# A change to a kernel

A Trainium2 kernel in raw Bass. Each change is traced through the code before it is run; then its result is given, and at the end why.

## The inputs

From the reference program:

~~~python
D_MODEL = 2048
BATCH = 1
SEQ = 256
DEPTH = 2
DEC_BATCH = 8
DEC_SEQ = 4
PAST_LEN = 2048
PAGE_SIZE = 128
N_MIXERS = 2
HEAD_SIZE = 64
N_HEADS = D_MODEL // HEAD_SIZE
DECAY_LORA = max(32, int(round(D_MODEL ** 0.5 * 1.8 / 32)) * 32)
AAA_LORA = max(32, int(round(D_MODEL ** 0.5 * 1.8 / 32)) * 32)
MV_LORA = max(32, int(round(D_MODEL ** 0.5 * 1.3 / 32)) * 32)
GATE_LORA = max(32, int(round(D_MODEL ** 0.8 * 0.6 / 32)) * 32)
GN_EPS = 64e-5
LN_EPS = 1e-5
POOL_WINDOWS = (2, 4, 8, 16)
POOL_GROUPS = len(POOL_WINDOWS)
POOL_GROUP_WIDTH = D_MODEL // POOL_GROUPS
POOL_BUF = max(POOL_WINDOWS) - 1
D_FF = int(math.ceil(8 * D_MODEL / 3 / 256)) * 256
ALPHA = (2 * DEPTH) ** 0.25
BETA = (8 * DEPTH) ** -0.25
N_RWKV = (DEPTH + N_MIXERS - 1) // N_MIXERS
N_POOL = DEPTH // N_MIXERS
kernel_name = "rwkv7_pool_interleaved_deepnorm_step"
_drawn_inputs = setup_inputs
def setup_inputs(seed: int = 0) -> dict:
    key = jax.random.key(seed)
    ks = iter(jax.random.split(key, 40))
    nrm = lambda shape, s: jax.random.normal(next(ks), shape, jnp.float32) * s
    D, H, N = D_MODEL, N_HEADS, HEAD_SIZE
    G, W = POOL_GROUPS, POOL_GROUP_WIDTH
    nv = max(N_RWKV - 1, 1)
    return {
        "x_prompt": nrm((BATCH, SEQ, D), 1.0),
        "x_sample": nrm((DEC_BATCH, DEC_SEQ, D), 1.0),
        "state_wkv": nrm((N_RWKV, DEC_BATCH, H, N, N), 0.3),
        "state_shift": nrm((N_RWKV, DEC_BATCH, D), 1.0),
        "state_pool": nrm((N_POOL, DEC_BATCH, POOL_BUF, D), 1.0),
        "ln_g": 1.0 + nrm((DEPTH, 2, D), 0.05),
        "ln_b": nrm((DEPTH, 2, D), 0.02),
        "rw_mu": jax.random.uniform(next(ks), (N_RWKV, 6, D), jnp.float32),
        "rw_wr": nrm((N_RWKV, D, D), D ** -0.5),
        "rw_wk": nrm((N_RWKV, D, D), D ** -0.5),
        "rw_wv": nrm((N_RWKV, D, D), D ** -0.5),
        "rw_wo": nrm((N_RWKV, D, D), D ** -0.5 * BETA),
        "rw_w0": jax.random.uniform(next(ks), (N_RWKV, D), jnp.float32, -3.0, 1.0),
        "rw_w1": nrm((N_RWKV, D, DECAY_LORA), D ** -0.5),
        "rw_w2": nrm((N_RWKV, DECAY_LORA, D), 0.1 * DECAY_LORA ** -0.5),
        "rw_a0": nrm((N_RWKV, D), 0.1),
        "rw_a1": nrm((N_RWKV, D, AAA_LORA), D ** -0.5),
        "rw_a2": nrm((N_RWKV, AAA_LORA, D), 0.3 * AAA_LORA ** -0.5),
        "rw_v0": nrm((nv, D), 0.1),
        "rw_v1": nrm((nv, D, MV_LORA), D ** -0.5),
        "rw_v2": nrm((nv, MV_LORA, D), 0.3 * MV_LORA ** -0.5),
        "rw_g1": nrm((N_RWKV, D, GATE_LORA), D ** -0.5),
        "rw_g2": nrm((N_RWKV, GATE_LORA, D), GATE_LORA ** -0.5),
        "rw_kk": 0.85 + nrm((N_RWKV, D), 0.05),
        "rw_ka": 1.0 + nrm((N_RWKV, D), 0.05),
        "rw_rk": nrm((N_RWKV, H, N), 0.1),
        "rw_gn_g": 1.0 + nrm((N_RWKV, D), 0.05),
        "rw_gn_b": nrm((N_RWKV, D), 0.02),
        "pool_w": nrm((N_POOL, G, W, W), W ** -0.5 * BETA),
        "pool_scale": 1.0 + nrm((N_POOL, D), 0.1),
        "ffn_w_in": nrm((DEPTH, D, 2 * D_FF), D ** -0.5),
        "ffn_w_down": nrm((DEPTH, D_FF, D), D_FF ** -0.5 * BETA),
    }
def setup_inputs(seed=0):
    import zlib
    import numpy as np
    out = dict(_drawn_inputs(seed))
    spreads = {}
    factors = {'rw_w1': 5.821, 'rw_w2': 5.273, 'rw_kk': 12.206, 'rw_gn_g': 5.953, 'rw_gn_b': 21.806}
    for name, (base, spread) in spreads.items():
        noise = np.random.default_rng([zlib.crc32(name.encode()), seed]).standard_normal(out[name].shape)
        drawn = base * np.exp(spread * noise) if base else spread * noise
        out[name] = jnp.asarray(drawn.astype(out[name].dtype))
    for name, factor in factors.items():
        out[name] = (out[name] * factor).astype(out[name].dtype)
    return out
~~~

## The kernel

This version passes the check below. Parts that the changes do not touch are left out, as marked.

~~~python
from contextlib import ExitStack
import numpy as np
import concourse.bass as bass
from concourse import mybir
F32 = mybir.dt.float32
F32R = mybir.dt.float32r
ACT = mybir.ActivationFunctionType
ALU = mybir.AluOpType
D = 2048
SEQ = 256
NSEQ, NSTEP = 8, 4
NS = NSEQ * NSTEP
T = SEQ + NS
# ... lines 14 to 16 left out
P = 128
KC = D // P
FC = FF // P
HG = FC // 2
# ... lines 21 to 23 left out
BUF = 15
ALPHA = 4.0 ** 0.25
# ... lines 26 to 28 left out
CH = 64
SLAB = dict(first=4, ffn0=24, pool=176, ffn1=180)
OUT = dict(first=0, o=20, ffn0=36, pool=156, ffn1=172)
FFN_SLABS, FFN_OUTS = 76, 60
# ... lines 33 to 36 left out
BESIDE = {1: "w", 2: "w", 3: "w", 4: "w", 5: "a", 6: "a", 7: "a", 8: "a", 9: "g", 10: "g", 11: "g", 12: "g", 14: "k",
# ... lines 38 to 45 left out
MU_ROW = dict(r=0, w=1, k=2, v=3, a=4, g=5)
PCOL = dict(w0=96, a0=112, k_k=128, k_a=144, r_k=160, gn_g=176, gn_b=192, scale=208, ln_g=256, ln_b=320)
def shape_constants():
# ... lines 49 to 52 left out
    perm = np.concatenate([c.astype(np.float32) for c in cols], 1)
# ... lines 54 to 59 left out
    notstart = np.ones(T)
    notstart[0:SEQ:CH] = 0
    notstart[SEQ::NSTEP] = 0
    half = lambda m: np.tile(m, (2, 1))
    ci, cj = np.arange(CH)[:, None], np.arange(CH)[None, :]
    wkv = [same & (i < j), same & (i <= j), half(ci < cj)] + [half(level(CH, m)) for m in (2, 4, 8, 16, 32)]
    wkv += [half(level(CH, 1).T), half(np.eye(CH))]
    wkv += [np.tile(s4 & up, (4, 1)), np.tile(s4 & upi, (4, 1)), np.tile(level(NS, 1).T, (4, 1)),
            np.tile(level(NS, 2), (4, 1)), np.tile(np.eye(NS), (4, 1)),
            np.tile(t4[:, None] // NSTEP == np.arange(NSEQ)[None, :], (4, 1)), np.tile(notstart, (P, 1))]
    wkv = np.concatenate([c.astype(np.float32) for c in wkv], 1)
    inv = np.ones((4, 16), np.float32)
# ... lines 72 to 78 stand in the diff
        self.eng, self.sem, self.per, self.i, self.n = eng, sem, per, 0, 0
    def turn(self, i):
        assert self.per == 0 or self.n in (0, self.per), self.n
        self.i, self.n = i, 0
    def __call__(self, ins):
        self.n += 1
        ins.then_inc(self.sem, 1)
        self.eng.wait_ge(self.sem, self.i * self.per + self.n)
def build(nc, x_prompt, x_sample, state_wkv, state_shift, state_pool, ln_g, ln_b, rw_mu, rw_wr, rw_wk, rw_wv,
          rw_wo, rw_w0, rw_w1, rw_w2, rw_a0, rw_a1, rw_a2, rw_g1, rw_g2, rw_kk, rw_ka, rw_rk, rw_gn_g, rw_gn_b,
          pool_w, pool_scale, ffn_w_in, ffn_w_down, c_perm, c_wkv, c_inv,
          y_prompt, y_sample, wkv_p, shift_p, pool_p, wkv_s, shift_s, pool_s):
    ctx = ExitStack()
    with ctx:
        base = (nc.sbuf_base + 31) // 32 * 32
        place = {}
        def at(name, shape, dt, offset):
            n = 4
            for s in shape[1:]:
                n *= s
            place[name] = (offset, offset + n)
            return nc.alloc_sbuf_tensor_at(name, shape, dt, offset=base + offset)
        def after(name):
            return place[name][1]
        def sem(name):
            return ctx.enter_context(nc.semaphore(name))
        RAW = at("RAW", [P, 4, 2048], F32, 0)
        WH = at("WH", [P, 2, 2048], F32R, after("RAW"))
        WL = at("WL", [P, 2, 2048], F32R, after("WH"))
        X = at("X", [P, KC, T + 1], F32, after("WL"))
        XPS = at("XPS", [P, KC, NS], F32, after("X"))
        PAR = at("PAR", [P, 3 * P], F32, after("XPS"))
        OMU = at("OMU", [P, 96], F32, after("PAR"))
        CP = at("CP", [P, 4 * P], F32, after("OMU"))
        TM = at("TM", [P, 2, T], F32, after("CP"))
        LHH = at("LHH", [P, 4, T], F32R, after("TM"))
        LHL = at("LHL", [P, 4, T], F32R, after("LHH"))
        MH = [None, None]
        ML = [None, None]
        MH[0] = at("MH0", [P, KC, T], F32R, after("LHL"))
        ML[0] = at("ML0", [P, KC, T], F32R, after("MH0"))
        MH[1] = at("MH1", [P, KC, T], F32R, after("ML0"))
        ML[1] = at("ML1", [P, KC, T], F32R, after("MH1"))
        R = at("R", [P, KC, T], F32, after("ML1"))
# ... lines 123 to 166 left out
        for b in range(2):
            z = Tiles()
            t = {n: ring(f"{n}_{b}", shape) for n, shape in TILES.items()}
            t |= {n: at(f"{n}_{b}", shape, F32, place[f"{o}_{b}"][0]) for n, (o, shape) in SHARED.items()}
# ... lines 171 to 177 left out
            pairs.append(z)
        hid = place["MH1"][0]
        HH = at("HH", [P, HG, T], F32R, hid)
        HL = at("HL", [P, HG, T], F32R, after("HH"))
        assert after("HL") <= after("XX")
# ... lines 183 to 197 stand in the diff
        SUM = at("SUM", [P, T], F32, place["LHH"][0])
        IDN = CP[:, 0:P]
        AVG = CP[:, P:2 * P]
        HEADS = CP[:, 2 * P:3 * P]
        HEADAVG = CP[:, 3 * P:4 * P]
# ... lines 203 to 225 left out
        def par(name, c):
            return PAR[:, bass.ds(PCOL[name] + c, 1)]
# ... lines 228 to 242 left out
        row_ready = sem("row_ready")
        out_free = sem("out_free")
# ... lines 245 to 267 left out
        hl_ready = sem("hl_ready")
# ... lines 269 to 351 left out
        def evicted(n):
            kind, at = OUTPUTS[n]
            return {"gate": (yg_ready, at + 1), "early": (early_ready, at + 1),
                    "late": (out_free, 4 + OUT["o"] + at + 1)}[kind]
        OUTPUTS = [("gate", c) for c in range(12)] + [("early", m) for m in range(KC)] + [("gate", c) for c in range(12, 16)]
# ... lines 357 to 363 stand in the diff
        @block.sync
        def _(sp):
            sp.dma_start(CP[:, :], c_perm).then_inc(const_in, 16)
            for b in range(4):
                cols = slice(b * 512, (b + 1) * 512)
                sp.dma_start(XROW[:, b, 0:2, :], x_prompt[0][:, cols].rearrange("(a p) n -> p a n", p=P))\
                  .then_inc(xrow_in[b], 16)
                sp.dma_start(XROW[0:NS, b, 2, :], x_sample.rearrange("b t d -> (b t) d")[:, cols])\
                  .then_inc(xrow_in[b], 16)
                sp.dma_start(XROW[NS:NS + NSEQ, b, 2, :], state_shift[0][:, cols]).then_inc(xrow_in[b], 16)
# ... lines 374 to 376 left out
            for n, name in enumerate(FIRST):
# ... lines 378 to 385 left out
                if n == 3:
                    sp.wait_ge(x_ready, KC)
                    sp.dma_start(XKEEP, X[:, :, 1:T + 1]).then_inc(xkept, 16)
# ... lines 389 to 403 left out
            sp.wait_ge(slab_used, 2 + SLAB["ffn0"])
# ... lines 405 to 438 left out
                                 RAW[:, j, 0:HH2 * P].rearrange("p (k m) -> p k m", k=HH2),
                                 w_down[r0:r0 + HH2 * P, bass.ds((2 * i + j // 2) * P, P)]
                                 .rearrange("(k p) m -> p k m", p=P))
            ffn(0)
            for j in range(4):
# ... lines 444 to 450 stand in the diff
            pool.sem_inc(x_bank_free, 6)
            for j in range(4):
                pool.sem_inc(raw_landed[j], 16)
            pool.sem_inc(hi_ready, SLAB["first"])
            pool.sem_inc(lo_ready, SLAB["first"] + 4)
            pool.sem_inc(slab_used, SLAB["first"] + 2)
            pool.sem_inc(out_free, 4)
            pool.sem_inc(hl_ready, 2)
            pool.sem_inc(pc_lo, 3)
            pool.sem_inc(pc_used, 3)
            for z in pairs:
                for steps in (z.pe, z.dve, z.act, z.npe, z.ndve, z.nact, z.dpe, z.ddve, z.dact):
                    pool.sem_inc(steps.sem, steps.n)
                pool.sem_inc(z.store_done, 1)
# ... lines 465 to 473 left out
            pool.dma_start(shift_p[0], x_prompt[0, SEQ - 1:SEQ, :]).then_inc(stores, 16)
            pool.dma_start(shift_s[0], x_sample[:, NSTEP - 1, :]).then_inc(stores, 16)
            pool.dma_start(pool_s[0][:, 0:BUF - NSTEP, :], state_pool[0][:, NSTEP:BUF, :]).then_inc(stores, 16)
# ... lines 477 to 483 left out
            def results(z, i, more):
# ... lines 485 to 502 left out
                pool.sem_inc(z.store_done, 1)
            pool.wait_ge(slab_used, 2 + SLAB["ffn0"])
# ... lines 505 to 507 left out
            states(pairs[1], 0)
            with pool.Fori(0, KC // 2 - 1) as i:
                for z in pairs:
                    results(z, i, True)
            for z in pairs:
                results(z, KC // 2 - 1, False)
# ... lines 514 to 520 stand in the diff
                        if k:
# ... lines 522 to 555 stand in the diff
                pool.dma_start(y_prompt[0].rearrange("(a p) d -> p a d", p=P)[:, :, cs], YROW[:, 0:2, cs])\
                    .then_inc(final_stores, 16)
                pool.dma_start(y_sample.rearrange("b t d -> (b t) d")[:, cs], YROW[0:NS, 2, cs])\
                    .then_inc(final_stores, 16)
            pool.wait_ge(final_stores, 16 * 8)
        @block.tensor
        def _(pe):
# ... lines 563 to 568 left out
            def take_bank(o):
                pe.wait_ge(out_free, o + 1)
# ... lines 571 to 623 left out
            def pair(z, p, i, part, done):
# ... lines 625 to 636 left out
                if part == DENSE:
                    def ready(steps, step, turn=0):
# ... lines 639 to 857 left out
            pe.wait_ge(out_free, 4 + len(FIRST))
            weave("D" * PHASES[DENSE], pair, (0, 0, DENSE))
            pe.wait_ge(wkv_const, 16)
            def units():
# ... lines 862 to 868 left out
                for e, (kind, m, a) in enumerate(UNITS):
# ... lines 870 to 889 left out
                    for k in range(4):
                        ins = three(bank[n % 2][:, 0:T], PH[slot][:, k * P:(k + 1) * P], PL[slot][:, k * P:(k + 1) * P],
                                    MH[0][:, k0 + k, :], ML[0][:, k0 + k, :], first and k == 0, last and k == 3)
                    ins.then_inc(pc_used, 1)
                    if last:
                        n += 1
                    yield
            out = units()
            turns("pe", pair, out)
# ... lines 899 to 906 stand in the diff
                        ins = pe.matmul(PS[5][:, 0:T], AVG, SQ[:, c, :], start=c == 0, stop=c == KC - 1)
                ins.then_inc(ln["var"], 1)
            def ffn(layer, lnk):
                for g in range(2):
                    s0 = SLAB[f"ffn{layer}"] + g * FFN_SLABS
                    o0 = OUT[f"ffn{layer}"] + g * FFN_OUTS
                    def up(j, k):
                        return three(PS[j][:, 0:T], WH[:, j % 2, k * P:(k + 1) * P], WL[:, j % 2, k * P:(k + 1) * P],
                                     MH[0][:, k, :], ML[0][:, k, :], k == 0, k == KC - 1)
# ... lines 916 to 921 left out
                    if g == 0:
                        take_slab(s0 + 1)
                        take_bank(o0 + 1)
                        for k in range(KC):
                            pe.wait_ge(ln["lo"], HALVED[lnk] + k + 1)
# ... lines 927 to 938 left out
                    def outputs(i, js):
                        for j in js:
                            c = 4 * i + j // 2
                            take_slab(s1 + 8 * i + j)
                            if j % 2 == 0:
                                take_bank(o1 + c)
                            for k in range(HH2):
                                kk = (j % 2) * HH2 + k
                                if kk == HG - 1 and isinstance(i, int):
                                    pe.wait_ge(hl_ready, hidden_before + HG)
                                ins = three(PS[j // 2][:, 0:T], WH[:, j % 2, k * P:(k + 1) * P],
                                            WL[:, j % 2, k * P:(k + 1) * P], HH[:, kk, :], HL[:, kk, :],
                                            kk == 0, kk == HG - 1)
                            ins.then_inc(slab_used, 1)
                    outputs(0, range(8))
                    with pe.Fori(1, KC // 4) as i:
                        outputs(i, range(8))
# ... lines 956 to 977 stand in the diff
                take_slab(SLAB["pool"] + j)
                for m in range(4):
                    o = OUT["pool"] + 4 * j + m
                    take_bank(o)
                    for k in range(4):
                        c = k * 512 + m * P
                        ins = three(PS[m][:, 0:T], WH[:, j % 2, c:c + P], WL[:, j % 2, c:c + P],
# ... lines 985 to 990 stand in the diff
            for q in range(4):
                pe.wait_ge(ln["done"], 3 * KC + 4 * q + 4)
                for a, n in enumerate((P, P, NS)):
                    z = 3 * q + a
                    if z >= 2:
                        pe.wait_ge(yrow_ready, z - 1)
                    for c in range(4):
                        ins = pe.transpose(PS[6 + z % 2][0:n, c * P:(c + 1) * P],
                                           X[:, 4 * q + c, 1 + a * P:1 + a * P + n], IDN)
                    ins.then_inc(yt["T"], 1)
        @block.scalar
        def _(act):
            def hi(q, j, s, n=2048, rows=P):
                act.wait_ge(raw_landed[j], 16 * (q + 1))
                act.wait_ge(slab_used, s + 1)
                act.activation(WH[0:rows, j % 2, 0:n], RAW[0:rows, j, 0:n], ACT.Copy).then_inc(hi_ready, 1)
            def mix_hi(name, c):
# ... lines 1008 to 1012 left out
                act.activation(MH[m][:, c, :], mixed, ACT.Copy).then_inc(mixhi_ready, 1)
            for c in range(KC):
                act.wait_ge(x_turned, c + 1)
                act.activation(X[:, c, 1:T + 1], PS[c % 6][:, 0:T], ACT.Copy).then_inc(x_ready, 1)
            act.wait_ge(omu_ready, 1)
            widths = [KC * DL if name in ("w", "a") else 2048 for name in FIRST]
            def first_hi(n):
                s = SLAB["first"] + n
                if n == 2:
                    act.wait_ge(raw_landed[s % 4], 16 * (s // 4 + 1))
                    act.activation(RH[:, :], RAW[:, s % 4, :], ACT.Copy).then_inc(hi_ready, 1)
                    return
                hi(s // 4, s % 4, s, widths[n])
            def low_rank(j, n, rows, f):
                act.wait_ge(slab_used, SLAB["first"] + 2 + n + 1)
                if j >= 2:
                    act.wait_ge(lhl_ready, j - 1)
                act.activation(R[0:rows, 14 + j % 2, :], PS[n % 4][0:rows, 0:T], f).then_inc(lh_ready, 1)
                act.wait_ge(lh_ready, j + 1)
                act.activation(LHH[0:rows, j, :], R[0:rows, 14 + j % 2, :], ACT.Copy).then_inc(lhh_ready, 1)
# ... lines 1033 to 1038 left out
            for n, name in enumerate(FIRST):
# ... lines 1040 to 1048 left out
                else:
                    c = int(name[1:])
                    act.wait_ge(slab_used, SLAB["first"] + 2 + max(n, 2 if n else 0) + 1)
                    if c >= 14:
                        act.wait_ge(lhl_ready, 4)
                    act.activation(R[:, c, :], PS[n % 4][:, 0:T], ACT.Copy).then_inc(out_free, 1)
# ... lines 1055 to 1057 left out
            def unit_hi(e):
                if e < len(UNITS):
# ... lines 1060 to 1062 left out
                    act.activation(PH[slot][:, :], PR[slot][:, :], ACT.Copy).then_inc(pc_hi, 1)
            def piece_hi(p, j):
# ... lines 1065 to 1073 left out
                act.activation(PH[slot][0:rows, 0:n], PR[slot][0:rows, 0:n], ACT.Copy).then_inc(pc_hi, 1)
# ... lines 1075 to 1192 left out
            def last_mix(c):
                if c % 4 == 0:
                    act.wait_ge(*place_given("v", c))
                act.activation(MIXV[:, c, :], X[:, c, 1:T + 1], ACT.Copy,
                               scale=OMU[:, MU_ROW["v"] * KC + c:MU_ROW["v"] * KC + c + 1]).then_inc(tm_ready, 1)
# ... lines 1198 to 1211 left out
            def units():
                unit_hi(2)
                n = 0
                for e in range(len(UNITS) + 1):
                    unit_hi(e + AHEAD)
                    if e:
                        kind, m, a = UNITS[e - 1]
                        if kind == "gate":
                            for c in range(2 * m, 2 * m + 2):
                                act.wait_ge(yg_ready, c + 1)
                                act.activation(MH[0][:, c, :], R[:, c, :], ACT.Copy).then_inc(ygh_ready, 1)
                        if kind == "early" and a == EARLY - 1:
                            act.wait_ge(pc_used, 3 + ALL + e)
                            act.activation(OP[:, m, :], (D0, D1)[m % 2][:, 0:T], ACT.Copy).then_inc(early_ready, 1)
# ... lines 1226 to 1233 left out
            def layer_norm(k, halves):
                for q in range(4):
                    act.wait_ge(ln["cen"], 4 * k + q + 1)
                    if q == 0:
                        act.activation(LNS[:, 1, 0:1], IDN[:, 0:1], ACT.Sqrt)
                    act.activation(SQ[:, 4 * q:4 * q + 4, :], X[:, 4 * q:4 * q + 4, 1:T + 1], ACT.Square)\
                       .then_inc(ln["sq"], 1)
                act.wait_ge(ln["var"], k + 1)
                act.activation(LNS[:, 0, :], PS[5][:, 0:T], ACT.Copy, bias=LN_EPS).then_inc(ln["sd"], 1)
                act.wait_ge(ln["sd"], 2 * k + 1)
                act.activation(LNS[:, 0, :], LNS[:, 0, :], ACT.Sqrt).then_inc(ln["sd"], 1)
                with act.Fori(0, KC) as c:
                    act.wait_ge(ln["scaled"], k * KC + c + 1)
                    xc = X[:, bass.ds(c, 1), 1:T + 1].rearrange("p a t -> p (a t)")
                    if halves:
                        act.activation(MH[0][:, bass.ds(c, 1), :].rearrange("p a t -> p (a t)"), xc, ACT.Identity,
                                       bias=par("ln_b", k * KC + c))
                    act.activation(xc, xc, ACT.Identity, bias=par("ln_b", k * KC + c)).then_inc(ln["done"], 1)
            def ffn(layer, n_after):
                for g in range(2):
                    s0 = SLAB[f"ffn{layer}"] + g * FFN_SLABS
                    o0 = OUT[f"ffn{layer}"] + g * FFN_OUTS
                    def up(i, last):
                        for j in range(4):
                            hi(s0 // 4 + i + (j + 2) // 4, (j + 2) % 4, s0 + 4 * i + j + 2,
                               HH2 * P if last and j >= 2 else 2048)
                            if j % 2:
# ... lines 1261 to 1265 left out
                                act.activation(TM[:, b, :], PS[j - 1][:, 0:T], ACT.Sigmoid).then_inc(sg_ready, 1)
                                act.wait_ge(hid_ready, n + 1)
                                act.activation(HH[:, bass.ds(hc, 1), :].rearrange("p a t -> p (a t)"), TM[:, b, :],
                                               ACT.Copy).then_inc(hh_ready, 1)
# ... lines 1270 to 1273 left out
                    with act.Fori(0, KC // 2 - 1) as i:
                        for j in range(4):
                            hi(s1 // 4 + i + (j + 2) // 4, (j + 2) % 4, s1 + 4 * i + j + 2, HH2 * P)
                    for j in range(4):
                        i = KC // 2 - 1
                        if j >= 2 and g == 1 and n_after == 0:
                            continue
                        hi(s1 // 4 + i + (j + 2) // 4, (j + 2) % 4, s1 + 4 * i + j + 2, HH2 * P if j < 2 else 2048)
# ... lines 1282 to 1317 stand in the diff
                dve.wait_ge(hi_ready, s + 1)
                dve.tensor_tensor(WL[0:rows, j % 2, 0:n], RAW[0:rows, j, 0:n], WH[0:rows, j % 2, 0:n].bitcast(F32),
                                  ALU.subtract).then_inc(lo_ready, 1)
            def mix(name, c):
                row = MU_ROW[name] * KC + c
                if MIX[name] * KC + c >= 2:
                    dve.wait_ge(mixlo_ready, MIX[name] * KC + c - 1)
                dve.scalar_tensor_tensor(out=TM[:, c % 2, :], in0=XX[:, c, :], scalar=PAR[:, row:row + 1],
                                         in1=X[:, c, 1:T + 1], op0=ALU.mult, op1=ALU.add).then_inc(mt_ready, 1)
# ... lines 1327 to 1332 left out
            dve.memset(X[:, :, 0:1], 0.0).then_inc(edge_ready, 1)
            dve.wait_ge(edge_ready, 1)
            for c in range(KC):
# ... lines 1336 to 1347 left out
                if c == 11:
                    dve.wait_ge(par_turned, 1)
                    dve.tensor_copy(PAR[:, 0:P + 96], PS[7][:, 0:P + 96])
                    dve.tensor_copy(PAR[:, 256:384], PS[7][:, 256:384]).then_inc(par_ready, 1)
                    dve.wait_ge(par_ready, 1)
                    dve.tensor_scalar(OMU[:, :], PAR[:, 0:96], -1.0, 1.0, ALU.mult, ALU.add).then_inc(omu_ready, 1)
# ... lines 1354 to 1363 left out
            def low_rank(j, rows):
                dve.wait_ge(lhh_ready, j + 1)
                dve.tensor_tensor(LHL[0:rows, j, :], R[0:rows, 14 + j % 2, :], LHH[0:rows, j, :].bitcast(F32),
                                  ALU.subtract).then_inc(lhl_ready, 1)
                dve.sem_inc(out_free, 1)
# ... lines 1369 to 1377 left out
            for n, name in enumerate(FIRST):
                if n in BESIDE:
                    m = BESIDE[n]
                    c0 = 4 * (n - min(q for q in BESIDE if BESIDE[q] == m))
# ... lines 1382 to 1400 left out
            def piece_lo(p, j):
# ... lines 1402 to 1408 left out
                dve.tensor_tensor(PL[slot][0:rows, 0:n], PR[slot][0:rows, 0:n], PH[slot][0:rows, 0:n].bitcast(F32),
                                  ALU.subtract).then_inc(pc_lo, 1)
            def pair(z, p, i, part, done):
# ... lines 1412 to 1414 left out
                def link(ins, step):
                    z.dve.done(ins, step)
                    await_step(z.dve, step)
                def norm(step):
# ... lines 1419 to 1425 left out
                    if step == "cen":
                        dve.wait_ge(z.npe.sem, z.npe.value("mean", done))
# ... lines 1428 to 1434 left out
                        z.ndve.done(dve.tensor_tensor(y, y, z.BON, ALU.add), "done")
                if part == DENSE:
                    slots = {0: 2, 1: 3, 2: 4, 3: 5, 4: 6, 6: 7, 7: 8, 8: 9, 9: 10}
                    for ph in range(PHASES[DENSE]):
                        if ph in slots:
                            piece_lo(p, slots[ph])
                        if ph == 9:
                            await_step(z.dact, "root")
                            z.ddve.done(dve.reciprocal(z.YT, z.YT), "inv")
                            await_step(z.ddve, "inv")
# ... lines 1445 to 1573 left out
            def last_mix(c):
# ... lines 1575 to 1579 left out
                dve.scalar_tensor_tensor(out=to[:, SEQ:T], in0=XPS[:, c, :], scalar=mu, in1=to[:, SEQ:T],
                                         op0=ALU.mult, op1=ALU.add).then_inc(mt_ready, 1)
# ... lines 1582 to 1592 left out
            def units():
# ... lines 1594 to 1598 left out
                for e in range(len(UNITS) + 2):
# ... lines 1600 to 1604 left out
                    if 0 < e <= len(UNITS):
# ... lines 1606 to 1609 left out
                                dve.wait_ge(z.ndve.sem, z.ndve.value("done", c // 2))
# ... lines 1611 to 1616 left out
                        if kind == "late":
                            dve.wait_ge(pc_used, 3 + ALL + e)
                            dve.tensor_tensor(X[:, m, 1:T + 1], X[:, m, 1:T + 1], (D0, D1)[m % 2][:, 0:T], ALU.add)\
                               .then_inc(out_free, 1)
                    unit_lo(e + AHEAD)
                    b = e - (len(UNITS) - KC)
                    if 0 <= b < 4:
                        cs = slice(4 * b, 4 * b + 4)
# ... lines 1625 to 1627 left out
                        dve.scalar_tensor_tensor(out=X[:, cs, 1:T + 1], in0=X[:, cs, 1:T + 1], scalar=ALPHA,
                                                 in1=OP[:, cs, :], op0=ALU.mult, op1=ALU.add).then_inc(added, 1)
                        dve.wait_ge(added, b + 1)
                    yield
            out = units()
            turns("dve", pair, out)
            for z in pairs:
                dve.wait_ge(z.ndve.sem, z.ndve.value("done", KC // 2 - 1))
# ... lines 1636 to 1651 stand in the diff
                dve.wait_ge(ln["cen"], 4 * k + 4)
                def scaled(c):
                    dve.scalar_tensor_tensor(out=xcur(c), in0=xcur(c), scalar=par("ln_g", k * KC + c),
                                             in1=LNS[:, 1, :], op0=ALU.mult, op1=ALU.mult).then_inc(ln["scaled"], 1)
                def low(c):
                    dve.wait_ge(ln["done"], k * KC + c + 1)
                    dve.tensor_tensor(one(ML[0], c), xcur(c), one(MH[0], c).bitcast(F32), ALU.subtract)\
                       .then_inc(ln["lo"], 1)
                if not halves:
                    with dve.Fori(0, KC) as c:
                        scaled(c)
                    return
                for c in range(3):
                    scaled(c)
                with dve.Fori(0, KC - 3) as c:
                    scaled(c + 3)
                    low(c)
                for c in range(KC - 3, KC):
                    low(c)
            def ffn(layer, n_after):
                for g in range(2):
                    s0 = SLAB[f"ffn{layer}"] + g * FFN_SLABS
                    o0 = OUT[f"ffn{layer}"] + g * FFN_OUTS
                    def up(i, last):
                        for j in range(4):
                            lo(s0 + 4 * i + j + 2, (j + 2) % 4, HH2 * P if last and j >= 2 else 2048)
                            if j % 2:
# ... lines 1679 to 1688 left out
                                dve.sem_inc(out_free, 2)
# ... lines 1690 to 1696 left out
                    def down(i, j):
                        c = 4 * i + j // 2
                        dve.wait_ge(slab_used, s1 + 8 * i + j + 3)
                        if g == 0:
                            ins = dve.scalar_tensor_tensor(out=xcur(c), in0=xcur(c), scalar=ALPHA,
                                                           in1=PS[j // 2][:, 0:T], op0=ALU.mult, op1=ALU.add)
                        else:
                            ins = dve.tensor_tensor(xcur(c), xcur(c), PS[j // 2][:, 0:T], ALU.add)
                        ins.then_inc(out_free, 1)
                    with dve.Fori(0, KC // 4 - 1) as i:
                        for j in range(8):
                            if j % 2:
                                down(i, j)
                            lo(s1 + 8 * i + j + 2, (j + 2) % 4, HH2 * P)
                    for j in range(8):
# ... lines 1712 to 1773 stand in the diff
                for a, n in enumerate((P, P, NS)):
                    z = 3 * q + a
                    dve.wait_ge(yt["T"], z + 1)
                    dve.tensor_copy(YROW[0:n, a, q * 512:(q + 1) * 512], PS[6 + z % 2][0:n, :]).then_inc(yrow_ready, 1)
_INS = ["x_prompt", "x_sample", "state_wkv", "state_shift", "state_pool", "ln_g", "ln_b", "rw_mu", "rw_wr", "rw_wk",
        "rw_wv", "rw_wo", "rw_w0", "rw_w1", "rw_w2", "rw_a0", "rw_a1", "rw_a2", "rw_g1", "rw_g2", "rw_kk", "rw_ka",
        "rw_rk", "rw_gn_g", "rw_gn_b", "pool_w", "pool_scale", "ffn_w_in", "ffn_w_down"]
_OUTS = [(1, SEQ, D), (NSEQ, NSTEP, D), (1, 1, H, HN, HN), (1, 1, D), (1, 1, BUF, D), (1, NSEQ, H, HN, HN),
         (1, NSEQ, D), (1, NSEQ, BUF, D)]
def kernel(**inputs):
# ... lines 1784 to 1790 left out
    for name, a in given:
        arrays[f"in_{name}"] = a
        args.append(nc.dram_tensor(f"in_{name}", a.shape, _mybir.dt.from_np(a.dtype), kind="ExternalInput").ap())
    for i, shape in enumerate(_OUTS):
        args.append(nc.dram_tensor(f"out_{i}", shape, F32, kind="ExternalOutput").ap())
# ... lines 1796 to 1798 left out
~~~

## The check

Each version is built for the chip and then run in the instruction-level simulator with its race detector on. The run must end, and the outputs must be finite and agree with the reference within bounds. A version can fail by a data race, a semaphore race, a deadlock, NaN or inf, wrong values, a read of memory that it has not written, or a refusal by the build. The simulator fills memory that was never written with NaN and refuses most reads of bytes that still belong to an earlier tile.

## Change 1, to the kernel above

~~~diff
--- before.py
+++ after.py
@@ -72,7 +72,14 @@
     for g in range(4):
         w = 2 << g
         inv[g] = w / np.minimum(w, np.arange(16) + 1).astype(np.float32)
-    return perm, wkv, np.tile(inv.reshape(1, 64), (P, 1)).astype(np.float32)
+    sel = np.zeros((P, 4, NSEQ, NSTEP), np.float32)
+    for g in range(4):
+        for b in range(NSEQ):
+            for t in range(NSTEP):
+                for u in range(max(0, 16 + t - (2 << g)), BUF):
+                    sel[b * BUF + u, g, b, t] = 1
+    inv = np.concatenate([np.tile(inv.reshape(1, 64), (P, 1)), sel.reshape(P, 128)], 1)
+    return perm, wkv, inv.astype(np.float32)
 NW = 256 + 8 * CH + 64 + 32 * 3 + 8 + T
 class Chain:
     def __init__(self, eng, sem, per=0):
@@ -183,15 +190,13 @@
         SQ = at("SQ", [P, KC, T], F32, hid)
         LNS = at("LNS", [P, 2, T], F32, after("SQ"))
         EP = [at("EP0", [P, KC, BUF + SEQ], F32, hid)]
-        EP.append(at("EP1", [P, KC, BUF + SEQ], F32, after("EP0")))
-        ES1 = at("ES1", [P, KC, NSEQ, BUF + NSTEP], F32, after("EP1"))
-        ES = [at("ES0", [P, KC, NSEQ, BUF + NSTEP], F32, after("ES1")), ES1]
-        assert place["ES0"][0] >= after("LNS")
-        CI = at("CI", [P, 4, 16], F32, after("ES0"))
+        EP.append(at("EP1", [P, KC, BUF + SEQ], F32, after("LNS")))
+        TR = at("TR", [48, D], F32, after("EP1"))
+        YN = at("YN", [P, KC, NS], F32, after("TR"))
+        CI = at("CI", [P, 192], F32, max(after("YN"), after("HL")))
         DP = at("DP", [P, KC, T], F32, after("CI"))
         PAST = at("PAST", [P, D], F32, place["DP"][0])
         assert after("DP") <= after("XX")
-        TR = at("TR", [48, D], F32, place["MH0"][0])
         YROW = at("YROW", [P, 3, D], F32, place["LNS"][1])
         assert after("YROW") <= after("XX")
         PS = [ctx.enter_context(nc.psum_tensor(f"PS{i}", [P, 512], F32)) for i in range(8)]
@@ -357,7 +362,7 @@
         OUTPUTS += [("late", m) for m in range(KC)]
         ln = {n: sem("ln_" + n) for n in ("x", "mean", "cen", "sq", "var", "sd", "rstd", "scaled", "done", "lo", "sum")}
         HALVED = {0: 0, 2: KC}
-        pl = {n: sem("pool_" + n) for n in ("pastT", "past", "ext", "d", "hi", "lo", "scaled", "trT", "self", "es")}
+        pl = {n: sem("pool_" + n) for n in ("pastT", "ext", "d", "hi", "lo", "trT", "self", "alpha")}
         tr_stored = sem("tr_stored")
         yt = {n: sem("yt_" + n) for n in ("T", "free")}
         block = ctx.enter_context(nc.Block())
@@ -444,7 +449,7 @@
                 slab(SLAB["pool"] + j, j, RAW[:, j, :].rearrange("p (k m) -> p k m", k=4),
                      pool_w[0, j].rearrange("(k p) m -> p k m", p=P))
             ffn(1)
-        past_go, past_in, inv_in, tr_ready = sem("past_go"), sem("past_in"), sem("inv_in"), sem("tr_ready")
+        past_in, inv_in, tr_ready = sem("past_in"), sem("inv_in"), sem("tr_ready")
         yrow_ready = sem("yrow_ready")
         @block.gpsimd
         def _(pool):
@@ -514,7 +519,7 @@
             pool.sem_inc(wkv_done, 1)
             pool.wait_ge(wkv_done, 2)
             pool.dma_start(X[:, :, 1:T + 1], XKEEP).then_inc(xback, 16)
-            def sums(k, ready, at):
+            def sums(k, n, ready, at):
                 for c in range(KC):
                     pool.wait_ge(ready, at + c + 1)
                     if c == 0:
@@ -522,34 +527,15 @@
                             pool.wait_ge(ln["mean"], k)
                         ins = pool.tensor_copy(SUM[:, :], X[:, 0, 1:T + 1])
                     else:
-                        pool.wait_ge(ln["x"], KC * k + c)
+                        pool.wait_ge(ln["x"], KC * n + c)
                         ins = pool.tensor_tensor(SUM[:, :], SUM[:, :], X[:, c, 1:T + 1], ALU.add)
                     ins.then_inc(ln["x"], 1)
-            sums(0, out_free, 4 + OUT["o"])
-            sums(1, out_free, 4 + OUT["ffn0"] + 2 * FFN_OUTS - KC)
-            pool.wait_ge(past_go, 2)
+            sums(0, 0, out_free, 4 + OUT["o"])
             pool.dma_start(PAST[0:NSEQ * BUF, :], state_pool[0].rearrange("b t d -> (b t) d")).then_inc(past_in, 16)
-            pool.dma_start(CI[:, :, :], c_inv.rearrange("p (g t) -> p g t", g=4)).then_inc(inv_in, 16)
-            pool.wait_ge(ln["done"], 2 * KC)
-            def window(lv, c0, c1):
-                d, m = 1 << lv, (2 << lv) - 1
-                a, b = [ES[n][:, c0:c1, :, :].rearrange("p c b t -> p (c b) t") for n in (lv % 2, (lv + 1) % 2)]
-                pool.tensor_tensor(b[:, :, m:], a[:, :, m:], a[:, :, m - d:BUF + NSTEP - d], ALU.add)\
-                    .then_inc(pl["es"], 1)
-            for n, (c0, c1) in enumerate(((0, 4), (4, KC))):
-                pool.wait_ge(pl["past"], c1 // 4)
-                for c in range(c0, c1):
-                    ins = pool.tensor_copy(ES[0][:, c, :, BUF:],
-                                           X[:, c, SEQ + 1:T + 1].rearrange("p (b t) -> p b t", b=NSEQ))
-                ins.then_inc(pl["es"], 1)
-                pool.wait_ge(pl["es"], 2 * n + 1)
-                window(0, c0, c1)
-            for lv in range(1, 4):
-                pool.wait_ge(pl["es"], lv + 3)
-                window(lv, 4 * lv, KC)
+            pool.dma_start(CI[:, :], c_inv).then_inc(inv_in, 16)
+            sums(1, 1, out_free, 4 + OUT["ffn0"] + 2 * FFN_OUTS - KC)
             pool.wait_ge(stores, 16 * 3)
-            sums(2, pl["scaled"], 2)
-            sums(3, out_free, 4 + OUT["ffn1"] + 2 * FFN_OUTS - KC)
+            sums(3, 2, out_free, 4 + OUT["ffn1"] + 2 * FFN_OUTS - KC)
             for q in range(4):
                 cs = slice(q * 512, (q + 1) * 512)
                 pool.wait_ge(yrow_ready, 3 * q + 3)
@@ -899,8 +885,19 @@
             for _ in out:
                 pass
             def layer_norm(k):
-                pe.wait_ge(ln["x"], KC * (k + 1))
-                pe.matmul(PS[4][:, 0:T], AVG, SUM[:, :], start=True, stop=True).then_inc(ln["mean"], 1)
+                if k == 2:
+                    mean_of(3)
+                else:
+                    pe.wait_ge(ln["x"], KC * (k + 1 if k < 2 else k))
+                    pe.matmul(PS[4][:, 0:T], AVG, SUM[:, :], start=True, stop=True).then_inc(ln["mean"], 1)
+                if k == 1:
+                    pe.wait_ge(past_in, 16)
+                    pe.wait_ge(inv_in, 16)
+                    for c in range(KC):
+                        g = c // 4
+                        ins = pe.matmul(PS[6][:, c * NS:(c + 1) * NS], PAST[0:NSEQ * BUF, c * P:(c + 1) * P],
+                                        CI[0:NSEQ * BUF, 64 + g * NS:64 + (g + 1) * NS], start=True, stop=True)
+                    ins.then_inc(pl["pastT"], 1)
                 for q in range(4):
                     pe.wait_ge(ln["sq"], 4 * k + q + 1)
                     for c in range(4 * q, 4 * q + 4):
@@ -956,22 +953,19 @@
             layer_norm(0)
             ffn(0, 0)
             layer_norm(1)
-            pe.wait_ge(past_in, 16)
-            for c in range(KC):
-                if c % 4 == 0 and c >= 8:
-                    pe.wait_ge(pl["past"], c // 4 - 1)
-                ins = pe.transpose(PS[6 + c // 4 % 2][:, (c % 4) * P:(c % 4) * P + NSEQ * BUF],
-                                   PAST[0:NSEQ * BUF, c * P:(c + 1) * P], CP[0:NSEQ * BUF, 0:NSEQ * BUF])
-                if c % 4 == 3:
-                    ins.then_inc(pl["pastT"], 1)
             pe.wait_ge(ln["done"], 2 * KC)
-            pe.wait_ge(pl["past"], 4)
             for q in range(4):
                 if q >= 2:
                     pe.wait_ge(tr_ready, q - 1)
                 for c in range(4):
-                    ins = pe.transpose(PS[6 + q % 2][0:48, c * P:(c + 1) * P], X[:, 4 * q + c, T + 1 - 48:T + 1], IDN)
+                    ins = pe.transpose(PS[(7, 5)[q % 2]][0:48, c * P:(c + 1) * P], X[:, 4 * q + c, T + 1 - 48:T + 1], IDN)
                 ins.then_inc(pl["trT"], 1)
+            def mean_of(j):
+                for n in range(4 * j, 4 * j + 4):
+                    pe.wait_ge(out_free, 4 + OUT["pool"] + n + 1)
+                    ins = pe.matmul(PS[4][:, 0:T], AVG, X[:, n, 1:T + 1], start=n == 0, stop=n == KC - 1)
+                if j == 3:
+                    ins.then_inc(ln["mean"], 1)
             pe.wait_ge(out_free, OUT["pool"] + 4)
             for j in range(4):
                 pe.wait_ge(pl["lo"], j + 1)
@@ -985,6 +979,8 @@
                                     MH[0][:, 4 * j + k, :], ML[0][:, 4 * j + k, :], k == 0, k == 3)
                     ins.then_inc(row_ready, 1)
                 pe.drain().then_inc(slab_used, 1)
+                if j:
+                    mean_of(j - 1)
             layer_norm(2)
             ffn(1, 2)
             layer_norm(3)
@@ -1282,36 +1278,38 @@
             layer_norm(0, True)
             ffn(0, 2048)
             layer_norm(1, False)
-            for q in range(4):
-                act.wait_ge(pl["pastT"], q + 1)
-                for c in range(4 * q, 4 * q + 4):
-                    ins = act.activation(ES[0][:, c, :, 0:BUF],
-                                         PS[6 + q % 2][:, (c % 4) * P:(c % 4) * P + NSEQ * BUF]
-                                         .rearrange("p (b t) -> p b t", b=NSEQ), ACT.Copy)
-                ins.then_inc(pl["past"], 1)
+            def pool_hi(g):
+                gs = slice(4 * g, 4 * g + 4)
+                act.wait_ge(pl["d"], g + 1)
+                act.activation(MH[0][:, gs, :], DP[:, gs, :], ACT.Copy).then_inc(pl["hi"], 1)
+            def pool_alpha(g):
+                xs = X[:, 4 * g:4 * g + 4, 1:T + 1]
+                act.wait_ge(pl["trT"], g + 1)
+                act.activation(xs, xs, ACT.Copy, scale=ALPHA).then_inc(pl["alpha"], 1)
+            def pool_slab(j):
+                hi(SLAB["pool"] // 4 + j // 4, j % 4, SLAB["pool"] + j)
+            pool_hi(0)
+            pool_alpha(0)
             for q in range(4):
                 act.wait_ge(pl["trT"], q + 1)
-                act.activation(TR[:, q * 512:(q + 1) * 512], PS[6 + q % 2][0:48, :], ACT.Copy).then_inc(tr_ready, 1)
+                act.activation(TR[:, q * 512:(q + 1) * 512], PS[(7, 5)[q % 2]][0:48, :], ACT.Copy).then_inc(tr_ready, 1)
+            pool_hi(1)
+            pool_alpha(1)
             act.wait_ge(tr_ready, 4)
             act.dma_start(pool_p[0, 0], TR[1:16, :]).then_inc(tr_stored, 16)
             act.dma_start(pool_s[0][:, BUF - NSTEP:BUF, :], TR[16:48, :]).then_inc(tr_stored, 16)
-            act.wait_ge(tr_stored, 32)
-            for g in range(4):
-                act.wait_ge(pl["d"], g + 1)
-                act.activation(MH[0][:, 4 * g:4 * g + 4, :], DP[:, 4 * g:4 * g + 4, :], ACT.Copy)\
-                   .then_inc(pl["hi"], 1)
-            for j in range(4):
-                q = SLAB["pool"] // 4 + (j + 2) // 4
-                hi(q, (j + 2) % 4, SLAB["pool"] + j + 2)
-                for m in range(4):
-                    n = 4 * j + m
-                    act.wait_ge(row_ready, 0 + n + 1)
-                    act.wait_ge(pl["scaled"], n + 1)
-                    act.activation(TM[:, n % 2, :], PS[m][:, 0:T], ACT.Copy, scale=PAR[:, PCOL["scale"] + n:PCOL["scale"] + n + 1])\
-                       .then_inc(out_free, 1)
+            pool_hi(2)
+            pool_slab(2)
+            pool_alpha(2)
+            pool_hi(3)
+            pool_slab(3)
+            pool_alpha(3)
+            pool_slab(4)
+            pool_slab(5)
             layer_norm(2, True)
             ffn(1, 0)
             layer_norm(3, False)
+            act.wait_ge(tr_stored, 32)
         @block.vector
         def _(dve):
             def lo(s, j, n=2048, rows=P):
@@ -1636,16 +1634,16 @@
             dve.sem_inc(wkv_done, 1)
             for _ in out:
                 pass
-            lo(SLAB["ffn0"], 0)
-            lo(SLAB["ffn0"] + 1, 1)
             def xcur(c):
                 return X[:, bass.ds(c, 1), 1:T + 1].rearrange("p a t -> p (a t)")
-            def layer_norm(k, halves):
+            def layer_norm(k, halves, beside=None):
                 dve.wait_ge(ln["mean"], k + 1)
                 for q in range(4):
                     xs = X[:, 4 * q:4 * q + 4, 1:T + 1]
                     dve.tensor_tensor(xs, xs, PS[4][:, 0:T].unsqueeze(1).broadcast_to([P, 4, T]), ALU.subtract)\
                        .then_inc(ln["cen"], 1)
+                if beside is not None:
+                    beside()
                 dve.wait_ge(ln["sd"], 2 * k + 2)
                 dve.reciprocal(LNS[:, 1, :], LNS[:, 0, :]).then_inc(ln["rstd"], 1)
                 dve.wait_ge(ln["rstd"], k + 1)
@@ -1712,62 +1710,85 @@
                         i = KC // 4 - 1
                         if j % 2:
                             down(i, j)
-                        if not (j >= 6 and g == 1 and n_after == 0):
+                        if not (j >= 6 and g == 1 and n_after == 0) and not (j == 7 and g == 1):
                             lo(s1 + 8 * i + j + 2, (j + 2) % 4, HH2 * P if j < 6 else 2048)
-            layer_norm(0, True)
+            def first_slabs():
+                lo(SLAB["ffn0"], 0)
+                lo(SLAB["ffn0"] + 1, 1)
+            def before_pool():
+                lo(SLAB["pool"] + 1, 1)
+                dve.memset(EP[1][:, :, 0:BUF], 0.0)
+                dve.memset(X[:, :, 0:1], 0.0).then_inc(pl["ext"], 1)
+            layer_norm(0, True, first_slabs)
             ffn(0, 2048)
-            dve.wait_ge(out_free, 4 + OUT["pool"])
-            dve.sem_inc(past_go, 2)
-            layer_norm(1, False)
+            layer_norm(1, False, before_pool)
+            link = Chain(dve, pl["self"])
+            dve.wait_ge(pl["ext"], 1)
+            dve.wait_ge(pl["pastT"], 1)
+            dve.wait_ge(inv_in, 16)
             dve.wait_ge(ln["done"], 2 * KC)
-            link = Chain(dve, pl["self"])
-            dve.memset(EP[1][:, :, 0:BUF], 0.0)
-            dve.memset(X[:, :, 0:1], 0.0).then_inc(pl["ext"], 1)
-            dve.wait_ge(pl["ext"], 1)
-            dve.wait_ge(pl["pastT"], 4)
-            dve.wait_ge(inv_in, 16)
+            new = X[:, :, SEQ + 1:T + 1]
+            YT4 = YN[:, :, :].rearrange("p c (b t) -> p c b t", t=NSTEP)
+            link(dve.tensor_tensor(YN[:, :, 1:NS], new[:, :, 1:NS], new[:, :, 0:NS - 1], ALU.add))
+            link(dve.tensor_copy(YT4[:, :, :, 0], new.rearrange("p c (b t) -> p c b t", t=NSTEP)[:, :, :, 0]))
+            for t in (2, 3):
+                dve.tensor_tensor(YT4[:, 4:KC, :, t], YT4[:, 4:KC, :, t], YT4[:, 4:KC, :, t - 2], ALU.add)\
+                   .then_inc(pl["self"], 1)
+            link.n += 2
+            dve.wait_ge(pl["self"], link.n)
+            yn = YN[:, :, :].rearrange("p c n -> p (c n)")
+            link(dve.tensor_tensor(yn, yn, PS[6][:, 0:KC * NS], ALU.add))
             def low(g):
                 gs = slice(4 * g, 4 * g + 4)
                 dve.wait_ge(pl["hi"], g + 1)
                 dve.tensor_tensor(ML[0][:, gs, :], DP[:, gs, :], MH[0][:, gs, :].bitcast(F32), ALU.subtract)\
                    .then_inc(pl["lo"], 1)
-            for lv in range(4):
-                d, f = 1 << lv, 4 * lv
-                a, b = lv % 2, (lv + 1) % 2
-                m = (2 << lv) - 1
-                if lv == 0:
-                    link(dve.tensor_tensor(EP[1][:, 0:4, BUF:], X[:, 0:4, 1:SEQ + 1], X[:, 0:4, 0:SEQ], ALU.add))
-                else:
-                    link(dve.tensor_tensor(EP[b][:, f:KC, m:], EP[a][:, f:KC, m:], EP[a][:, f:KC, m - d:BUF + SEQ - d],
-                                           ALU.add))
-                win = 2 << lv
+            def doubled(lv):
+                d, f, m = 1 << lv, 4 * lv, (2 << lv) - 1
+                a, b = EP[lv % 2], EP[(lv + 1) % 2]
+                link(dve.tensor_tensor(b[:, f:KC, m:], a[:, f:KC, m:], a[:, f:KC, m - d:BUF + SEQ - d], ALU.add))
+            def differences(lv):
+                win, b = 2 << lv, EP[(lv + 1) % 2]
                 gs = slice(4 * lv, 4 * lv + 4)
-                link(dve.tensor_tensor(EP[b][:, gs, BUF:BUF + 16], EP[b][:, gs, BUF:BUF + 16],
-                                       CI[:, lv, :].unsqueeze(1).broadcast_to([P, 4, 16]), ALU.mult))
-                dve.scalar_tensor_tensor(out=DP[:, gs, 0:SEQ], in0=EP[b][:, gs, BUF:], scalar=1.0 / win,
+                link(dve.tensor_tensor(b[:, gs, BUF:BUF + 16], b[:, gs, BUF:BUF + 16],
+                                       CI[:, 16 * lv:16 * lv + 16].unsqueeze(1).broadcast_to([P, 4, 16]), ALU.mult))
+                dve.scalar_tensor_tensor(out=DP[:, gs, 0:SEQ], in0=b[:, gs, BUF:], scalar=1.0 / win,
                                          in1=X[:, gs, 1:SEQ + 1], op0=ALU.mult, op1=ALU.subtract)
-                if lv == 0:
-                    link(dve.tensor_tensor(EP[1][:, 4:KC, BUF:], X[:, 4:KC, 1:SEQ + 1], X[:, 4:KC, 0:SEQ], ALU.add))
-                dve.wait_ge(pl["es"], lv + 4 if lv else 2)
-                for c in range(4 * lv, 4 * lv + 4):
-                    ins = dve.scalar_tensor_tensor(
-                        out=DP[:, c, SEQ:T].rearrange("p (b t) -> p b t", b=NSEQ), in0=ES[b][:, c, :, BUF:],
-                        scalar=1.0 / win, in1=X[:, c, SEQ + 1:T + 1].rearrange("p (b t) -> p b t", b=NSEQ),
-                        op0=ALU.mult, op1=ALU.subtract)
-                ins.then_inc(pl["d"], 1)
-                if lv:
-                    low(lv - 1)
-            low(3)
-            dve.sem_inc(pl["scaled"], 2)
-            for j in range(4):
-                lo(SLAB["pool"] + j + 2, (j + 2) % 4)
+                dve.scalar_tensor_tensor(out=DP[:, gs, SEQ:T], in0=YN[:, gs, :], scalar=1.0 / win,
+                                         in1=X[:, gs, SEQ + 1:T + 1], op0=ALU.mult, op1=ALU.subtract)\
+                   .then_inc(pl["d"], 1)
+            def outputs(j):
+                dve.wait_ge(pl["alpha"], j + 1)
                 for m in range(4):
                     n = 4 * j + m
-                    dve.wait_ge(out_free, 4 + OUT["pool"] + n + 1)
-                    dve.scalar_tensor_tensor(out=X[:, n, 1:T + 1], in0=X[:, n, 1:T + 1], scalar=ALPHA,
-                                             in1=TM[:, n % 2, :], op0=ALU.mult, op1=ALU.add).then_inc(pl["scaled"], 1)
-            dve.wait_ge(pl["scaled"], 2 + KC)
-            layer_norm(2, True)
+                    dve.wait_ge(row_ready, n + 1)
+                    dve.scalar_tensor_tensor(out=X[:, n, 1:T + 1], in0=PS[m][:, 0:T], scalar=par("scale", n),
+                                             in1=X[:, n, 1:T + 1], op0=ALU.mult, op1=ALU.add).then_inc(out_free, 1)
+            link(dve.tensor_tensor(EP[1][:, 0:4, BUF:], X[:, 0:4, 1:SEQ + 1], X[:, 0:4, 0:SEQ], ALU.add))
+            differences(0)
+            link(dve.tensor_tensor(EP[1][:, 4:KC, BUF:], X[:, 4:KC, 1:SEQ + 1], X[:, 4:KC, 0:SEQ], ALU.add))
+            low(0)
+            doubled(1)
+            differences(1)
+            doubled(2)
+            low(1)
+            outputs(0)
+            differences(2)
+            lo(SLAB["pool"] + 2, 2)
+            doubled(3)
+            low(2)
+            outputs(1)
+            differences(3)
+            lo(SLAB["pool"] + 3, 3)
+            low(3)
+            outputs(2)
+            lo(SLAB["pool"] + 4, 0)
+            outputs(3)
+            def after_pool():
+                lo(SLAB["pool"] + 5, 1)
+            dve.wait_ge(out_free, 4 + OUT["pool"] + KC)
+            layer_norm(2, True, after_pool)
+            dve.wait_ge(tr_stored, 32)
             ffn(1, 0)
             layer_norm(3, False)
             for q in range(4):
~~~

### Trace

1. Hunks in order.
 - `shape_constants`: `c_inv` grows to 64+128=192 columns with a 0/1 matrix `sel`.
 - Placement: EP1 after LNS; new TR, YN and CI after it; ES removed; PAST still on DP.
 - `pl` names change and `past_go` goes.
 - gpsimd: `sums` gains `n`, window sums go, and the PAST and CI DMAs move between `sums(0)` and `sums(1)`.
 - PE: PS[6] gets the past sums in LN1, transposes use PS[7] and PS[5], and `mean_of` accumulates in PS[4].
 - ACT: ALPHA is applied to X in place, with slabs reordered.
 - DVE: `lo` calls are deferred into LN, YN is built, and PSUM outputs are evicted directly with `out_free`.

2. Placement in bytes from `hid` (T=288, HG=22). SQ 0..18432, LNS to 20736, EP1 (17344) to 38080, TR to 46272, YN (2048) to 48320. HH ends at 25344 and HL at 50688. CI starts at max(48320, 50688)=50688 and ends at 51456; DP ends at 69888. The old chain reached 34688+19456+256+18432=72832 under the same assert against XX, so the new assert holds.

3. Can the early PAST/CI DMAs hit live bytes? They cover 50688..59648. ffn0 uses HH/HL only to 50688, and LN0 only to 20736. `sums(0, 0, out_free, 4 + OUT["o"])` waits until every late output is evicted by DVE, behind its OP additions and the `pc_used` waits. ACT's reads of R for the gates precede those matmuls. The state-store lines are left out, but X is restored before this point. No printed live user remains.

4. Is `sel` right? Past row `b*15+u` is selected for u >= 16+t-w. For w=2, t=0 it gives u=14; for w=16, t=3 it gives u=3..14, 12 rows plus 4 new ones, 16 in all. The columns reshape to g*32+b*4+t, as `CI[0:120, 64 + g*NS:...]` reads them. The matmul is K=120, M=128, N=32; 16 of them fill exactly the 512 columns of PS[6]. Each `start=True` clears the bank's bits, not its data, per the Trainium skill's PSUM page, and none of these accumulate, so earlier columns survive.

5. YN. The first add gives x[t]+x[t-1] for flat columns 1..31; the copy sets columns 0,4,..,28 to x[0]. For chunks 4..15, t=2 adds YN at 0: x2+x1+x0. t=3 adds YN at 1: x3+x2+x1+x0. These two read 0,2 and 1,3 and write 2 and 3, disjoint. Chain count: 1, 2, then two increments, `link.n += 2`, wait 4. The PS[6] add follows with one PSUM input, and `pastT` >= 1 was awaited.

6. `before_pool` runs inside LN1, after centering. Does its memset meet ACT's LNS or PE's SQ? EP1 begins at 20736, after both; X column 0 is outside 1:T+1. HL bytes under EP1 were read by the ffn0 matmuls whose outputs already fed LN1's mean. RAW slot 1 for slab pool+1 is skipped by `j == 7 and g == 1` and taken here once, so `lo_ready` stays in order. Similarly `first_slabs` keeps both ffn0 slabs, before `ffn(0)` needs them.

7. Doubling. Level 0 fills EP1 columns 15.. with zeros in 0..14. Level 1 writes EP0 from 3, reading EP1 from 1. Level 2 writes EP1 from 7, reading EP0 from 3. Level 3 writes EP0 from 15, reading EP1 from 7. Every source is written, and each step is linked. EP0 overlays SQ, whose PE reads ended at `var`. DP overlays PAST, and `pastT` closed PE's reads.

8. In-place ALPHA on ACT: can it overtake a reader of X? Group g follows `pool_hi(g)`, which waits `d` >= g+1. The DVE reads of group 0 (YN, EP1, differences) precede d=1. Groups 4..15 enter EP1 before d=2. PE's transpose of the group is covered by `trT` >= g+1. ACT's own LN writes are covered transitively, as PE transposes only after `ln["done"]` 32.

9. Transpose banks: q=0,2 use PS[7], q=1,3 use PS[5]. q=2 waits `tr_ready` 1, q=3 waits 2. PS[5]'s earlier variance was read before `ln["done"]`. LN2's variance writes wait for ACT's `sq`, after ACT's TR copies. No two engines share a bank unguarded.

10. Deadlock check. DVE gives d1, EP1 tail, low(0), d2, low(1), outputs(0). ACT: hi(0), alpha(0) after trT 1, four TR copies, hi(1). The TR copies need only PE transposes, which need only `ln["done"]` and TR copies. PE j=0 needs lo 1 and slab pool+0, available; row_ready 4 releases outputs(0). PE j=1 then `mean_of(0)` waits out_free 161..164, given by outputs(0). Next, slab pool+2 needs slab pool+0 used: yes, before DVE's `lo(pool+2)`. low(2), outputs(1), d4, slab pool+3 after pool+1 used, low(3), outputs(2). Slab pool+4 waits pool+2 used, PE j=2, whose inputs were given. outputs(3) needs alpha(3), ahead of slab 4 on ACT. Slab pool+5 needs PE j=3 and is read by `after_pool`. No cycle.

11. Banks of the products: `take_bank` for n needs out_free >= OUT+n+1, so n-4 evicted. DVE's increment sits on the PSUM read itself. `PS*scale + ALPHA*X` equals the old formula; PAR 208..223 was loaded by the 0:224 copy.

12. Means. PS[4] starts at n=0 and stops at n=15; products in PS[0..3] do not clear that bank's bits. DVE's LN1 read of PS[4] ended before `ln["done"]` 32. Each X read waits its out_free value. `mean` becomes 3 after `mean_of(3)`. For LN3, `sums(3, 2, ...)` waits mean 3, starts from x=32, ends at 48, and PE waits KC*3=48. Counts match.

13. TR's store: ACT no longer waits at once. EP1 (to 38080), YN and DP miss TR; LN2's SQ misses it. Only HL in ffn1 overlaps, written by DVE, behind `dve.wait_ge(tr_stored, 32)`. HH ends at 25344.

14. MH0/ML0 rewritten by LN2: this follows mean 3, after all pool products in PE order. Operand types are legal: fp32 matmuls, PSUM read by DVE with a `[P,1]` scalar, DMA touching only SBUF and DRAM.

15. The riskiest access is the in-place ALPHA write on X, closed by `act.wait_ge(pl["d"], g + 1)` with `trT`; next is the early PAST DMA, closed by the `out_free` waits of `sums(0)`. Nothing printed fails, so a pass is forecast, with residual doubt in the hidden lifetimes under CI and PAST.

Verdict before the run: it passes the check (chance of passing: 83 in 100).

### Result

The version passed the check. It also gave the right result on a Trainium2 chip.

## Why change 1 passed

A near version failed with a data race:

~~~text
RaceCondition: Single-core race (core 0)
WRITE(HL_172) without proper synchronization with prior op READ(TR_177) that updates tr_stored to 16, but this WRITE only waited on tr_stored >= 0. The prior op is SDMA packets on HWDGE queue of Activation (qActDynamicHW) engines 0,1,2,3,4,5,6,7,8,9,10,11,12,13,14 (#0 on engine 0).
Prior Instruction I-16610 : ACT DMACopy wait:S[tr_ready]>=4 out=[dt.float32@out_4_set:[[2048, 15], [1, 2048]]] in=[dt.float32@TR_177_set+2048:[[2048, 15], [1, 2048]]] queue=qActDynamicHW mode=Copy oob_is_err=True cce_op=AluOpType.bypass single_packet=False ant_dge_precooked=True  update:S[tr_stored]+=16
[cut]
~~~

From that version to this one:

~~~diff
--- before.py
+++ after.py
@@ -1789,4 +1789,5 @@
             dve.wait_ge(out_free, 4 + OUT["pool"] + KC)
             layer_norm(2, True, after_pool)
+            dve.wait_ge(tr_stored, 32)
             ffn(1, 0)
             layer_norm(3, False)
~~~

The change moves `TR` out of `MH0` to `after("EP1")`, bytes 38080 to 46272 from `hid`. `HL` spans 25344 to 50688 there, so the second FFN rewrites all of `TR`'s bytes. The change also removes the `act.wait_ge(tr_stored, 32)` that followed the two stores, leaving ACT's only such wait after `layer_norm(3, False)`. In this version `dve.wait_ge(tr_stored, 32)` before `ffn(1, 0)` keeps it right. DVE writes `HL`, and two DMAs of 16 each read `TR`, so 32 means both have finished.

The near version lacks exactly that line. Its message names WRITE(HL_172) against the READ(TR_177) of the `pool_p` store, with the write having waited only on `tr_stored >= 0`. The DMA waits `tr_ready` at 4 to start, but nothing made DVE wait for its end. The rule comes from the message and from the DMA page: only the full semaphore count shows that a DMA is finished.

The other moved accesses are ordered too. The in-place `ALPHA` write follows `pl["d"]` and `pl["trT"]`. Each pool output is read by the DVE instruction that increments `out_free`.

The trace in hindsight. The forecast was right. Step 13 decided it: it found `HL` over `TR` and the DVE wait, and the near run confirms that pair. One part is false: "Only HL in ffn1 overlaps". `YROW` starts at 20736 and ends at 45312, so it also overlaps `TR` from 38080; DVE writes it after the same wait. Step 15 ranked the `ALPHA` write and the `PAST` DMA as riskiest and left out the wait that the near run tests. Step 3 rested partly on left-out lines about the bytes under `CI` and `PAST`; the clean run settles that doubt for this program, and the chip result was right as well.

To carry over. When a DMA's source buffer moves and the wait after the DMA is dropped or deferred, list every later buffer over the new bytes and find, on each writing engine, a wait that covers the full completion count, directly or transitively, before its first write.
